# Conditioned two-layer trunk with gated FFNs, recurrent and multi-branch attention mixers

A Trainium2 kernel in Tile, and a series of changes to it. Each change is traced through the code, then its result is given.

The kernel runs a 256-token, 1024-wide trunk whose weight pieces arrive through `Stream`: DMAs fill seven `raw` slots, and ScalarE and VectorE split each piece into a high and a low float32r half so that `mm3` forms a product from three matmuls. Each FFN and mixer accumulates its output projection in PSUM, and the returned steps finish it before `update` folds it into the residual. `mixer1` runs eight attention units; each adds a compressed branch, prepared by `cmp_soft` and `cmp_trans` into `pc`, to two softmax branches, while `filler` interleaves query projections and output steps. Semaphores are derived from the reads and writes of each tile in code order, a slot is claimed at a tile's first write, and blocks under `in_order()` keep TensorE, VectorE and ScalarE in the written order.

## The inputs

The reference program's inputs, by name, type and shape:

~~~text
x: float32 [1, 256, 1024]
c: float32 [1, 1024]
mod_w: float32 [2, 1024, 9216]
mod_b: float32 [2, 9216]
norm_g: float32 [2, 3, 1024]
ffn_w1: float32 [2, 2, 1024, 5632]
ffn_w2: float32 [2, 2, 2816, 1024]
mix0_in_w: float32 [1, 1024, 2560]
lru_conv_w: float32 [1, 4, 512]
lru_conv_b: float32 [1, 512]
lru_wa: float32 [1, 8, 64, 64]
lru_ba: float32 [1, 8, 64]
lru_wx: float32 [1, 8, 64, 64]
lru_bx: float32 [1, 8, 64]
lru_lambda: float32 [1, 512]
mix0_out_w: float32 [1, 1024, 1024]
mix1_in_w: float32 [1, 1024, 1840]
cmp_pos: float32 [1, 2, 32, 64]
cmp_w1: float32 [1, 2, 2048, 128]
cmp_w2: float32 [1, 2, 128, 64]
mix1_out_w: float32 [1, 1024, 1024]
final_norm_g: float32 [1024]
~~~

## The kernel

This version passes the check below. Parts that the changes do not touch are left out, as marked.

~~~python
from contextlib import ExitStack
import numpy as np
import concourse.bass as bass
import concourse.tile as tile
from concourse import mybir
from concourse._compat import with_exitstack
F32 = mybir.dt.float32
F32R = mybir.dt.float32r
BF16 = mybir.dt.bfloat16
ACTF = mybir.ActivationFunctionType
ALU = mybir.AluOpType
AX = mybir.AxisListType
P = 128
D = 1024
KD = 8
S = 256
NFF = 22
EPS = 1e-6
NEG = -1e30
RAW_BUFS = 7
SPL_BUFS = 7
XTRA = 5
HEAD = 6
CST = dict(ident=(0, 128), tri=(128, 256), rot=(384, 128), ropec=(512, 256), ropes=(768, 256),
           cmask=(1024, 32), valid=(1056, 2), vsel=(1058, 512))
NCST = 1570
PRM = dict(ng=(0, 48), fg=(48, 8), mb=(56, 144), cw=(200, 16), cb=(216, 4), ba=(220, 4), bx=(224, 4),
           lam=(228, 4), pos=(232, 32))
NPRM = 264
# ... lines 30 to 38 left out
def o_after(head, j):
    if head > 2 or j > 4:
        return [j - 2]
    return [[], [0], [1, 2]][j - 2]
class Stream:
    def __init__(self, nc, pool, junk, cond, wst, mst, modraw, items, halved):
        self.halved = halved
        self.nc, self.pool, self.junk, self.cond = nc, pool, junk, cond
        self.wst, self.mst, self.modraw = wst, mst, modraw
        self.items = items
        self.dma_ptr = 0
        self.ptr = 0
        self.raw = {}
        self.split = {}
        self.n_free = 0
        self.done_m = set()
    def issue(self):
        while self.dma_ptr < len(self.items) and self.dma_ptr - self.ptr < RAW_BUFS:
            kind, i = self.items[self.dma_ptr]
            t = self.pool.tile([P, 1024], F32, tag="raw", name="raw", bufs=RAW_BUFS)
            self.nc.sync.dma_start(out=t, in_=(self.wst if kind == "w" else self.mst)[i])
            self.raw[self.dma_ptr] = t
            self.dma_ptr += 1
    def step(self):
        nc = self.nc
        if self.ptr >= len(self.items):
            return False
        kind, i = self.items[self.ptr]
        raw = self.raw.pop(self.ptr)
        if kind == "w":
            pool, bufs = self.extra if i in range(SPL_BUFS, SPL_BUFS + XTRA) else (self.pool, SPL_BUFS)
            h = pool.tile([P, 1024], F32R, tag="wh", name="wh", bufs=bufs)
            l = pool.tile([P, 1024], F32R, tag="wl", name="wl", bufs=bufs)
            nc.scalar.activation(out=h, in_=raw, func=ACTF.Copy)
            n = 2 if i in self.halved else 1
            for o in range(0, 1024, 1024 // n):
                cols = slice(o, o + 1024 // n)
                nc.vector.tensor_tensor(out=l[:, cols], in0=raw[:, cols], in1=h.bitcast(F32)[:, cols],
                                        op=ALU.subtract)
            self.split[i] = (h, l)
        else:
            nc.vector.scalar_tensor_tensor(
                out=self.junk, in0=raw, scalar=1.0, in1=self.cond, op0=ALU.mult, op1=ALU.mult,
                accum_out=self.modraw[i // 8][:, i % 8:i % 8 + 1])
            self.done_m.add(i)
        self.ptr += 1
        self.issue()
        return True
    def need(self, i):
        while i not in self.split:
            assert self.step(), "stream blocked"
        return self.split[i]
    def need_m(self, i):
        while i not in self.done_m:
            assert self.step(), "stream blocked"
    def free(self, i):
        assert i == self.n_free
        del self.split[i]
        self.n_free += 1
@with_exitstack
def hybrid_trunk_kernel(ctx: ExitStack, tc: tile.TileContext, xT, c, wst, mst, prm_d, cst_d, wab_d, cw1_d, cw2_d,
                        out_d, n0, n1):
    nc = tc.nc
    V, A, PE, G = nc.vector, nc.scalar, nc.tensor, nc.gpsimd
    const = ctx.enter_context(tc.tile_pool(name="const", bufs=1))
    wp = ctx.enter_context(tc.tile_pool(name="wp", bufs=1))
    tmp = ctx.enter_context(tc.tile_pool(name="tmp", bufs=2))
    accp = ctx.enter_context(tc.tile_pool(name="accp", bufs=2, space=bass.MemoryType.PSUM))
# ... lines 107 to 110 left out
    def banks_for(name, n, n_y):
        banks4.close()
        psq["ps"] = banks4.enter_context(tc.tile_pool(name=name, bufs=n, space=bass.MemoryType.PSUM))
        if n_y:
            psq["y"] = banks4.enter_context(tc.tile_pool(name=name + "y", bufs=n_y, space=bass.MemoryType.PSUM))
    def banks_std():
        banks4.close()
        upper.close()
        psq["ob"] = upper.enter_context(tc.tile_pool(name="accq", bufs=2, space=bass.MemoryType.PSUM))
        banks_for("psp", 4, 0)
    def banks_att():
        banks4.close()
        upper.close()
        pool = banks4.enter_context(tc.tile_pool(name="att", bufs=1, space=bass.MemoryType.PSUM))
        def bank(tag, n):
            return pool.tile([P, n, 512] if n > 1 else [P, 512], F32, tag=tag, name=tag)
        return bank
    banks_std()
    def ps():
        return psq["ps"].tile([P, 512], F32, tag="ps", name="ps")
    def ybank():
        return psq["y"].tile([P, 512], F32, tag="y", name="y")
    def oa():
        return accp.tile([P, 512], F32, tag="oa", name="oa")
    def ob():
        return psq["ob"].tile([P, 512], F32, tag="ob", name="ob")
    def mm(out, lhsT, rhs, start, stop=False):
        PE.matmul(out, lhsT, rhs, start=start, stop=stop, skip_group_check=True)
    def mm3(out, a, b, start, stop=False):
        mm(out, a[0], b[0], start)
        mm(out, a[0], b[1], False)
        mm(out, a[1], b[0], False, stop)
    def move(out, in_):
        nc.sync.dma_start(out=out.bitcast(F32), in_=in_.bitcast(F32))
    def split(h, l, src):
        A.activation(out=h, in_=src, func=ACTF.Copy)
        V.tensor_tensor(out=l, in0=src, in1=h.bitcast(F32), op=ALU.subtract)
    def at(w, k):
        return w[0][:, k * P:(k + 1) * P], w[1][:, k * P:(k + 1) * P]
    prm = const.tile([P, NPRM], F32, name="prm")
    nc.sync.dma_start(out=prm, in_=prm_d)
    cond = const.tile([P, D], F32, name="cond")
    nc.sync.dma_start(out=cond[0:1], in_=c.partition_broadcast(1))
    x = const.tile([P, KD, S], F32, name="x")
    nc.sync.dma_start(out=x, in_=xT)
    cst = const.tile([P, NCST], F32, name="cst")
    def C(name):
        o, n = CST[name]
        return cst[:, o:o + n]
    def PR(name):
        o, n = PRM[name]
        return prm[:, o:o + n]
    junk = const.tile([P, D], BF16, name="junk")
    modraw = [const.tile([P, 8], F32, name=f"modraw{i}") for i in range(18)]
    modv = [const.tile([P, 8], F32, name=f"modv{i}") for i in range(18)]
    HH = const.tile([P, KD, S + 2], F32R, name="HH")
    HL = const.tile([P, KD, S + 2], F32R, name="HL")
    G.memset(HH[:, :, S + 1:S + 2].bitcast(F32), 0.0)
    G.memset(HL[:, :, S + 1:S + 2].bitcast(F32), 0.0)
    ones = const.tile([P, P], F32, name="ones")
    G.memset(ones, 1.0)
    over_d = const.tile([P, 1], F32, name="over_d")
    G.memset(over_d, 1.0 / D)
    epst = const.tile([P, 1], F32, name="epst")
    G.memset(epst, EPS)
    dummy = const.tile([P, 1], F32, name="dummy")
    def hk(k, w=S):
        return HH[:, k, 0:w], HL[:, k, 0:w]
    def in_order():
        return tc.manual_schedule(engines={nc.tensor.engine, nc.vector.engine, nc.scalar.engine})
    def preload(func, after):
        A.activation(out=dummy, in_=after, func=func, scale=0.0, bias=epst)
    nf0, nf = len(ffn_order(HEAD)), len(ffn_order(2))
    base = {}
    off = 0
# ... lines 186 to 188 left out
    def weave(w0, nw, ms, lead, tail):
        out, mi = [], 0
        for q in range(nw):
            out.append(("w", w0 + q))
            want = 0 if q < lead else -(-len(ms) * (q + 1 - lead) // (nw - lead - tail))
            while mi < min(want, len(ms)):
                out.append(("m", ms[mi]))
                mi += 1
        return out
# ... lines 198 to 214 left out
    sp8 = const.tile([P, 4], F32, name="sp8")
    nsp8 = const.tile([P, 4], F32, name="nsp8")
    sp_t = const.tile([P, 6, 4], F32, name="sp_t")
# ... lines 218 to 242 left out
    def mod_chunk(n):
        if n not in made:
            made.add(n)
            for i in range(8 * n, 8 * n + 8):
                st.need_m(i)
            V.tensor_tensor(out=modv[n], in0=modraw[n], in1=PR("mb")[:, 8 * n:8 * n + 8], op=ALU.add)
        return modv[n]
    def gain(l, i, k0=0, k1=KD):
        o = 8 * (3 * l + i)
        return PR("ng")[:, o + k0:o + k1]
    cache = {}
    def params(l, i):
        if (l, i) not in cache:
            a = const.tile([P, 8], F32, name=f"amp{l}{i}")
            V.scalar_tensor_tensor(out=a, in0=mod_chunk(9 * l + 3 * i + 1), scalar=1.0, in1=gain(l, i),
                                   op0=ALU.add, op1=ALU.mult)
            cache[l, i] = a, mod_chunk(9 * l + 3 * i)
        return cache[l, i]
    def gate_of(l, i):
        if ("g", l, i) not in cache:
            g = mod_chunk(9 * l + 3 * i + 2)
            if i != 1:
                h = const.tile([P, 8], F32, name=f"hg{l}{i}")
                V.tensor_scalar(out=h, in0=g, scalar1=0.5, scalar2=None, op0=ALU.mult)
                g = h
            cache["g", l, i] = g
        return cache["g", l, i]
    class Stats:
        def __init__(self):
            self.s = tmp.tile([P, 2 * S], F32, tag="sqs", name="sqs", bufs=1)
            self.f = self.s[:, 0:S]
            self.sq = [None] * 4
        def square(self, b, ds=None):
            if self.sq[b] is None:
                self.sq[b] = tmp.tile([P, 2 * S], F32, tag="sq", name="sq", bufs=4)
            if ds is None:
                A.activation(out=self.sq[b], in_=x[:, 2 * b:2 * b + 2].rearrange("p k t -> p (k t)"),
                             func=ACTF.Square)
            else:
                for d in ds:
                    o = d % 2 * S
                    A.activation(out=self.sq[b][:, o:o + S], in_=x[:, d], func=ACTF.Square)
        def add(self, b):
            V.tensor_tensor(out=self.s, in0=self.sq[0] if b == 1 else self.s, in1=self.sq[b], op=ALU.add)
        def fold(self):
            V.tensor_tensor(out=self.f, in0=self.s[:, 0:S], in1=self.s[:, S:2 * S], op=ALU.add)
        def add_half(self, b, h):
            V.tensor_tensor(out=self.f, in0=self.f, in1=self.sq[b][:, h * S:(h + 1) * S], op=ALU.add)
        def sums(self):
            self.bank = ob()
            for t in range(2):
                mm(self.bank[:, t:t + 1], self.f[:, t * P:(t + 1) * P], over_d, t == 0, t == 1)
        def root(self):
            rt, rs = [tmp.tile([P, 2], F32, tag=t, name=t) for t in ("rt", "rs")]
            A.activation(out=rt, in_=self.bank[:, 0:2], func=ACTF.Sqrt, bias=epst)
            V.reciprocal(out=rs, in_=rt)
            return rs
        def spread(self):
            rs = self.root()
            self.dg = tmp.tile([P, S], F32, tag="t", name="dg", bufs=3)
# ... lines 303 to 305 left out
        def bcast(self):
            mm(self.bank[:, S:2 * S], ones, self.dg, False, True)
            rbs = tmp.tile([P, S], F32, tag="rbs", name="rbs", bufs=1)
            A.activation(out=rbs, in_=self.bank[:, S:2 * S], func=ACTF.Copy)
            return rbs
    def update(d, accs, gate):
        V.scalar_tensor_tensor(out=x[:, d], in0=accs[d // 2][:, d % 2 * S:d % 2 * S + S], scalar=gate[:, d:d + 1],
                               in1=x[:, d], op0=ALU.mult, op1=ALU.add)
    def transition(prev, amp, shift, p0, lag):
        steps, accs, gate, after = prev
        split(HH[:, :, S], HL[:, :, S], shift)
        st.need(p0 + 4)
        ws = [st.need(p0 + q) for q in range(4)]
        sts = Stats()
        banks = []
        def group(k):
            for q in range(4):
                mm3(banks[q][:, 0:S + 2], at(ws[q], k), hk(k, S + 2), k == 0, k == KD - 1)
        def high(d):
            A.activation(out=HH[:, d, 0:S], in_=x[:, d], func=ACTF.Identity, scale=amp[:, d:d + 1])
        def low(d):
            V.scalar_tensor_tensor(out=HL[:, d, 0:S], in0=x[:, d], scalar=amp[:, d:d + 1],
                                   in1=HH[:, d, 0:S].bitcast(F32), op0=ALU.mult, op1=ALU.subtract)
# ... lines 329 to 370 left out
    def make_h(ks, rbs, amp, shift, hook=None):
        ts = {}
        def low(k):
            V.scalar_tensor_tensor(out=HL[:, k, 0:S], in0=ts.pop(k), scalar=shift[:, k:k + 1],
                                   in1=HH[:, k, 0:S].bitcast(F32), op0=ALU.add, op1=ALU.subtract)
        for k in ks:
            t = ts[k] = tmp.tile([P, S], F32, tag="t", name="t", bufs=3)
# ... lines 378 to 384 left out
    def ffn(name, l, i, prev):
# ... lines 386 to 388 left out
        fp = tc.tile_pool(name=f"ffn{name}", bufs=4)
# ... lines 390 to 392 left out
        def finish(j, sa, in1):
            g = pool.tile([P, S], F32, tag="g", name="g", bufs=2)
            in1(g, sa)
            gh = pool.tile([P, S], F32R, tag="gh", name="gh", bufs=HEAD)
            gl = pool.tile([P, S], F32R, tag="gl", name="gl", bufs=HEAD)
            split(gh, gl, g)
            gs[j] = (gh, gl)
        def evac(j, bank):
            s = pool.tile([P, S], F32, tag="s", name="s", bufs=2)
            A.activation(out=s, in_=bank[:, 0:S], func=ACTF.Silu)
            finish(j, s, lambda g, s: V.tensor_tensor(out=g, in0=s, in1=bank[:, S:2 * S], op=ALU.mult))
        def o_tile(j, d):
            if j == 0 and d % 2 == 0:
                accs[d // 2] = oa() if d < 4 else ob()
            mm3(accs[d // 2][:, d % 2 * S:d % 2 * S + S], at(st.need(idx["o", j]), d), gs[j],
                j == 0 and d % 2 == 0, j == NFF - 1)
        def o_all(j):
            for d in range(KD):
                o_tile(j, d)
            st.free(idx["o", j])
            del gs[j]
        def w1(j, half, k, bank):
            mm3(bank[:, half * S:(half + 1) * S], at(st.need(idx["ab"[half], j]), k), hk(k),
                half == 0 and k == 0, k == KD - 1)
        if prev is None:
# ... lines 418 to 429 left out
            amp = const.tile([P, 8], F32, name="amp00")
            shift = modv[0]
            made.update((0, 1))
            extra = tc.tile_pool(name="extra", bufs=1)
# ... lines 434 to 461 left out
        else:
            amp, shift = params(l, i)
            parts = {}
            def load(j):
                ba, bb = banks[2 * j], banks[2 * j + 1]
                ta = pool.tile([P, S], F32, tag="ta", name="ta", bufs=2)
                tb = pool.tile([P, S], F32, tag="tb", name="tb", bufs=2)
                sab = pool.tile([P, 2], F32, tag="sab", name="sab", bufs=2)
# ... lines 470 to 473 left out
                s = pool.tile([P, S], F32, tag="s", name="s", bufs=2)
                A.activation(out=s, in_=ta, func=ACTF.Silu, bias=sab[:, 0:1])
                parts[j] = tb, sab, s
            def gated(j):
                tb, sab, s = parts.pop(j)
                g = pool.tile([P, S], F32, tag="g", name="g", bufs=2)
                V.scalar_tensor_tensor(out=g, in0=tb, scalar=sab[:, 1:2], in1=s, op0=ALU.add, op1=ALU.mult)
                gh = pool.tile([P, S], F32R, tag="gh", name="gh", bufs=HEAD)
                gl = pool.tile([P, S], F32R, tag="gl", name="gl", bufs=HEAD)
# ... lines 483 to 488 left out
                def hook(k):
                    if k == 2:
                        preload(ACTF.Silu, rbs[:, 0:1])
                    if k == 4:
                        load(0)
# ... lines 494 to 522 left out
        def step(b):
            for d in (2 * b, 2 * b + 1):
                o_tile(NFF - 2, d)
                o_tile(NFF - 1, d)
            if b == 3:
                st.free(idx["o", NFF - 2])
                st.free(idx["o", NFF - 1])
                fp.__exit__(None, None, None)
        return [lambda b=b: step(b) for b in range(4)], accs, gate, gs[NFF - 1][0][:, 0:1].bitcast(F32)
    def attention(jobs, ap, filler):
        n = len(jobs)
        state = {}
        def scores(t):
            if jobs[t]["scores"] is None:
                return
            for n, parts in enumerate(jobs[t]["scores"]()):
                nm = ap.tile([P, 2], F32, tag="nm", name="nm", bufs=4)
                p = ap.tile([P, 3 * P], F32, tag="p", name="p", bufs=4)
                for s, o, w, c in ((parts[0], 0, P, 0), (parts[1], P, 2 * P, 1)):
                    V.tensor_tensor_reduce(p[:, o:o + w], s, tri[:, 2 * P - w:2 * P], -1.0, 3.0e38,
                                           ALU.add, ALU.min, nm[:, c:c + 1])
                sm = ap.tile([P, 2], F32, tag="sm", name="sm", bufs=4)
                state[t + n] = (nm, p, sm)
        def exps(t):
            nm, p, sm = state[t]
            for o, w, c in ((0, P, 0), (P, 2 * P, 1)):
                A.activation(out=p[:, o:o + w], in_=p[:, o:o + w], func=ACTF.Exp, scale=-1.0, bias=nm[:, c:c + 1],
                             accum_out=sm[:, c:c + 1])
        def norm(t):
            nm, p, sm = state[t]
            V.reciprocal(out=sm, in_=sm)
            if jobs[t]["gate"] is not None:
                V.tensor_tensor(out=sm, in0=sm, in1=jobs[t]["gate"], op=ALU.mult)
            for o, w, c in ((0, P, 0), (P, 2 * P, 1)):
                V.tensor_scalar(out=p[:, o:o + w], in0=p[:, o:o + w], scalar1=sm[:, c:c + 1], scalar2=None,
                                op0=ALU.mult)
        def trans(t):
# ... lines 560 to 563 left out
            th = ap.tile([P, 3 * P], F32, tag="pt", name="pt", bufs=3)
# ... lines 565 to 589 left out
    def rope(z, ap, rp):
        mm(rp[:, 0:S], C("rot"), z, True, True)
        t1 = ap.tile([P, S], F32, tag="rp1", name="rp1", bufs=1)
        t2 = ap.tile([P, S], F32, tag="rp2", name="rp2", bufs=1)
# ... lines 594 to 597 left out
    def gather(z, q):
        for e in range(2):
            nc.sync.dma_start(out=z[64 * e:64 * e + 64], in_=q[64 * e:64 * e + 16].rearrange("p i t -> p (i t)"))
    def scatter(q, z):
        for e in range(2):
            nc.sync.dma_start(out=q[64 * e:64 * e + 16].rearrange("p i t -> p (i t)"), in_=z[64 * e:64 * e + 64])
    def proj(idx, out, between=()):
        w = st.need(idx)
        for k in range(KD):
# ... lines 607 to 617 left out
    class OutProj:
        def __init__(self, p0, pool, bufs):
            self.p0, self.pool, self.bufs = p0, pool, bufs
            self.y = {}
            self.accs = [None] * 4
            self.todo = []
# ... lines 624 to 631 left out
        def ready(self, k, src):
            self.y[k] = [self.pool.tile([P, S], F32R, tag=t, name=t, bufs=self.bufs) for t in ("yh", "yl")]
            split(*self.y[k], src)
            self.todo += [(k, d) for d in range(KD)]
        def some(self, n):
            while n > 0 and self.todo and self.todo[0][0] != KD - 1:
                self.one(*self.todo.pop(0))
                n -= 1
        def step(self, b):
            if b == 0:
                self.some(100)
            for d in (2 * b, 2 * b + 1):
                self.one(KD - 1, d)
    def mixer0(prev):
# ... lines 646 to 651 left out
        mp_ = tc.tile_pool(name="m0", bufs=1)
        mp = mp_.__enter__()
        op = OutProj(p0 + 20, mp, 6)
        qf = [mp.tile([P, 4, S], F32, name=f"qf{w}") for w in range(2)]
        vp = mp.tile([P, 2, 4, 192], F32, name="vp")
        G.memset(vp[:, :, :, 64:128], 0.0)
        with tc.tile_pool(name="lru", bufs=1) as lp:
            wab = lp.tile([P, 4, 2, P], F32, name="wab")
            nc.sync.dma_start(out=wab, in_=wab_d)
            xc = lp.tile([P, 4, S], F32, name="xc")
            rg = lp.tile([P, 4, S], F32, name="rg")
            ig = lp.tile([P, 4, S], F32, name="ig")
            aa = lp.tile([P, 4, S], F32, name="aa")
            th = lp.tile([P, 4, S], F32, name="th")
            sb = lp.tile([P, 4], F32, name="sb")
            z = [lp.tile([P, S], F32, name=f"z{w}") for w in range(2)]
            side = []
            def drain(budget):
                while side and budget > 0:
                    cost, f = side.pop(0)
                    f()
                    budget -= cost
            def unrope(w):
                scatter(qf[w], rope(z[w], lp, ob()))
            def q_part(t):
                V.tensor_tensor(out=aa[:, t], in0=qb[t][:, 0:S], in1=rbs, op=ALU.mult)
                V.tensor_copy(out=sb[:, t:t + 1], in_=qb[t][:, S:S + 1])
            def q_done(t):
                V.tensor_scalar(out=qf[0][:, t], in0=aa[:, t], scalar1=sb[:, t:t + 1], scalar2=0.125, op0=ALU.add,
                                op1=ALU.mult)
                if t == 3:
                    gather(z[0], qf[0])
# ... lines 684 to 701 left out
            def drive(t):
                A.activation(out=th[:, t:t + 2], in_=th[:, t:t + 2], func=ACTF.Sqrt)
                V.tensor_tensor(out=ig[:, t:t + 2], in0=ig[:, t:t + 2], in1=th[:, t:t + 2], op=ALU.mult)
            def scan(t):
                V.tensor_tensor_scan(rg[:, t], aa[:, t], ig[:, t], 0.0, ALU.mult, ALU.add)
            def x_done(t, bank):
                A.activation(out=th[:, t], in_=bank[:, 0:S], func=ACTF.Copy)
                side.append((1.2, lambda: conv(t, th[:, t])))
            side += [(0.4, lambda t=t: q_part(t)) for t in range(4)]
            side += [(0.3, lambda t=t: q_done(t)) for t in range(4)]
            xb = [oa(), oa()]
            proj2(p0 + 4, p0 + 5, xb[0][:, 0:S], xb[1][:, 0:S])
            for t in range(2):
                x_done(t, xb[t])
            drain(0.8)
            for t in (2, 3):
                b = oa()
                proj(p0 + 4 + t, b[:, 0:S])
                x_done(t, b)
                drain(1.2)
            for i in range(4):
                b = oa()
                proj(p0 + 8 + i, b[:, 0:S])
                A.activation(out=qf[1][:, i], in_=b[:, 0:S], func=ACTF.Copy)
                if i == 3:
                    gather(z[1], qf[1])
                drain(1.2)
            side += [(0, lambda t=t: gates(t)) for t in range(4)]
            side += [(0.8, lambda t=t: decay(t)) for t in range(4)]
            side += [(0.8, lambda t=t: drive(t)) for t in (0, 2)]
            side += [(0.6, lambda t=t: scan(t)) for t in range(4)]
            side.append((0, lambda: preload(ACTF.Gelu_apprx_tanh, rg[:, 3, 0:1])))
            vb = [ps(), ps()]
            for q in range(4):
                wh, wl = st.need(p0 + 12 + q)
                for kk in range(2):
                    k = 2 * q + kk
# ... lines 739 to 754 left out
            for t in range(4):
                b = oa()
                proj(p0 + 16 + t, b[:, 0:S])
                A.activation(out=th[:, t], in_=b[:, 0:S], func=ACTF.Gelu_apprx_tanh)
# ... lines 759 to 762 left out
        ap_ = tc.tile_pool(name="att0", bufs=2)
        ap = ap_.__enter__()
        jobs = []
        cur = {}
        for hd in range(8):
            i, e = hd // 2, hd % 2
            rows = slice(64 * e, 64 * e + 64)
            def ytile(i=i, e=e):
                if e == 0:
                    cur[i] = ybank()
                return cur[i]
            def done(i=i):
                b = cur.pop(i)
                op.ready(4 + i, b[:, 0:S])
            def scores(i=i, rows=rows):
                s = ps()
                q, k = qf[0][rows, i], qf[1][rows, i]
                mm(s[:, 0:P], q[:, 0:P], k[:, 0:P], True, True)
                mm(s[:, P:3 * P], q[:, P:2 * P], k, False, True)
                return [(s[:, 0:P], s[:, P:3 * P])]
            jobs.append(dict(scores=scores,
                             v=lambda kt, i=i, e=e: vp[:, kt, i, 64 * e:64 * e + P],
                             y=ytile, first=e == 0, last=e == 1, gate=None, done=done if e == 1 else None))
        def filler(t):
            op.some(5 if t < 6 else 4)
        banks_for("att0", 3, 1)
        attention(jobs, ap, filler)
        gate = gate_of(0, 1)
        params(0, 2)
        def step(b):
            op.step(b)
            if b == 3:
                ap_.__exit__(None, None, None)
                mp_.__exit__(None, None, None)
                banks_for("psp", 4, 0)
        return [lambda b=b: step(b) for b in range(4)], op.accs, gate, op.y[KD - 1][0][:, 0:1].bitcast(F32)
    def mixer1(prev):
        amp, shift = params(1, 1)
        p0 = base["m1"]
        with in_order():
            banks, rbs = transition(prev, amp, shift, p0, 3)
            make_h(range(KD), rbs, amp, shift)
            st.need(p0 + 6)
        mp_ = tc.tile_pool(name="m1", bufs=1)
        mp = mp_.__enter__()
        qf = [mp.tile([P, 4, S], F32, name=f"nqf{w}") for w in range(2)]
        qr = [mp.tile([P, 4, S], F32, name=f"nqr{w}") for w in range(2)]
        kf = mp.tile([P, 2, S], F32, name="kf")
        vp = mp.tile([P, 2, 2, P], F32, name="nvp")
        gts = mp.tile([P, 2, 48], F32, name="gts")
        kbd = mp.tile([P, 32], F32, name="kbd")
        G.memset(kbd, 0.0)
        vb4 = mp.tile([P, 4, P], F32, name="vb4")
        pc = [mp.tile([P, 2 * P], F32, name=f"pc{w}") for w in range(2)]
        cw2 = mp.tile([P, 2, P], F32, name="cw2")
        zk = mp.tile([P, S], F32, name="zk")
        zq = [mp.tile([P, S], F32, name=f"zq{w}") for w in range(2)]
        hid = [mp.tile([P, 2, 16], F32, name=f"hid{w}") for w in range(2)]
        identb = mp.tile([P, P], BF16, name="identb")
        maskb = mp.tile([P, 2, P], BF16, name="maskb")
# ... lines 823 to 826 left out
        def do_q(i, b):
            w = i // 4
            A.activation(out=qf[w][:, i % 4], in_=b, func=ACTF.Copy, scale=-0.125)
            if i % 4 == 3:
                gather(zq[w], qf[w])
                for e in range(2):
                    rows = slice(64 * e + 16, 64 * e + 64)
                    nc.sync.dma_start(out=qr[w][rows], in_=qf[w][rows])
        def rope_q(w, pool, bank):
            scatter(qr[w], rope(zq[w], pool, bank))
        with tc.tile_pool(name="cmp", bufs=1) as cp:
            cw1 = cp.tile([P, 2, 16, P], F32, name="cw1")
            nc.sync.dma_start(out=cw1, in_=cw1_d)
            m = cp.tile([P, 4, S], F32, name="m")
            sb = cp.tile([P, 4], F32, name="sb")
            kc = cp.tile([P, 2, S], F32, name="kc")
            b0, b1 = oa(), oa()
            proj2(p0 + 4, p0 + 5, b0[:, 0:S], b1[:, 0:S])
            for q in range(4):
                V.tensor_tensor(out=m[:, q], in0=banks[q][:, 0:S], in1=rbs, op=ALU.mult)
                V.tensor_copy(out=sb[:, q:q + 1], in_=banks[q][:, S:S + 1])
                A.activation(out=kc[:, q] if q < 2 else kf[:, q - 2], in_=m[:, q], func=ACTF.Identity,
                             bias=sb[:, q:q + 1])
            for w in range(2):
# ... lines 851 to 853 left out
            kx = cp.tile([P, 2, S], F32, name="kx")
# ... lines 855 to 863 left out
            for i in (2, 3):
                b = oa()
                proj(p0 + 4 + i, b[:, 0:S])
                do_q(i, b[:, 0:S])
            x2 = []
            for w in range(2):
                t = cp.tile([P, 16, 2, 15], F32, name=f"x2{w}")
                pos = PR("pos")[:, 16 * w:16 * w + 16]
                for half in range(2):
                    rows = slice(64 * half, 64 * half + 64)
                    for g in range(2):
                        a = (kc if g == half else kx)[rows, w]
                        src = bass.AP(tensor=a.tensor, offset=a.offset + half,
                                      ap=[list(a.ap[0]), [2, 16], [16, 15]])
                        V.tensor_tensor(out=t[rows, :, g, :], in0=src,
                                        in1=pos[rows].unsqueeze(2).to_broadcast([64, 16, 15]), op=ALU.add)
# ... lines 880 to 884 left out
            def hidden(w, q):
                o = hb[w][:, 0:32].rearrange("p (g c) -> p g c", g=2)[:, :, 0:15]
                for n in (2 * q, 2 * q + 1):
                    mm(o, cw1[:, w, n], x2[w][:, n], n == 0, n == 15)
            vb = [ps(), ps()]
            for q in range(3):
                wh, wl = st.need(p0 + 8 + q)
                for k in range(3 * q, min(3 * q + 3, KD)):
                    sl = slice((k - 3 * q) * 304, (k - 3 * q) * 304 + 304)
# ... lines 894 to 902 left out
                if q == 0:
                    rope_q(0, cp, ob())
            for t in range(2):
                A.activation(out=gts[:, t], in_=vb[t][:, 256:304], func=ACTF.Sigmoid)
# ... lines 907 to 912 left out
        ap_ = tc.tile_pool(name="att1", bufs=2)
        ap = ap_.__enter__()
        scb = {}
        def cmp_scores(i, bank=None):
            w = i // 4
            if bank is not None:
                scb[w] = bank
            for t in range(2):
                c = t * P + 32 * (i % 4)
                mm(scb[w][:, c:c + 32], qf[w][:, i % 4, t * P:(t + 1) * P], kbd, i % 4 == 0 and t == 0, i % 4 == 3)
        def cmp_soft(w):
            sc = ap.tile([P, 2, 8, 16], F32, tag="sc", name="sc", bufs=1)
            sc16 = sc.rearrange("p t h c -> p (t h) c")
            cm = C("cmask").rearrange("p (t c) -> p t c", t=2)
            V.tensor_tensor(out=sc, in0=scb[w][:, 0:2 * P].rearrange("p (t h c) -> p t h c", t=2, h=8),
                            in1=cm.unsqueeze(2).to_broadcast([P, 2, 8, 16]), op=ALU.add)
            nmx = ap.tile([P, 16], F32, tag="cnm", name="cnm", bufs=2)
            V.tensor_reduce(out=nmx, in_=sc16, axis=AX.X, op=ALU.max)
            V.tensor_tensor(out=sc16, in0=sc16, in1=nmx.unsqueeze(2).to_broadcast([P, 16, 16]), op=ALU.subtract)
            A.activation(out=sc, in_=sc, func=ACTF.Exp)
            sm = ap.tile([P, 16], F32, tag="csm", name="csm", bufs=2)
            V.tensor_reduce(out=sm, in_=sc16, axis=AX.X, op=ALU.add)
            V.reciprocal(out=sm, in_=sm)
            for t in range(2):
                v = sm[:, 8 * t:8 * t + 8].rearrange("p (i g) -> p i g", g=2)
                gt = gts[:, t].rearrange("p (g i c) -> p i g c", g=2, c=3)[:, 4 * w:4 * w + 4, :, 0]
                V.tensor_tensor(out=v, in0=v, in1=gt, op=ALU.mult)
            V.tensor_scalar(out=sm[:, 0:8], in0=sm[:, 0:8], scalar1=C("valid")[:, 0:1], scalar2=None, op0=ALU.mult)
            V.tensor_tensor(out=sc16, in0=sc16, in1=sm.unsqueeze(2).to_broadcast([P, 16, 16]), op=ALU.mult)
            return sc
        def cmp_trans(w, sc, bank):
            scf = sc.rearrange("p t h c -> p (t h c)")
            for t in range(2):
                PE.transpose(bank[:, t * P:t * P + P], scf[:, t * P:t * P + P], ident)
            A.activation(out=pc[w], in_=bank[:, 0:2 * P], func=ACTF.Copy)
        bk = ps()
# ... lines 949 to 952 left out
        hid4 = ap.tile([P, 4, 32], F32, name="hid4", bufs=1)
# ... lines 954 to 956 left out
            cmp_scores(i)
        bv = ps()
        mm(bv[:, 0:P], hid4.rearrange("p a c -> p (a c)"), cw2[:, 1], True, True)
        V.tensor_tensor(out=vb4, in0=bv[:, 0:P].unsqueeze(1).to_broadcast([P, 4, P]),
                        in1=C("vsel").rearrange("p (a d) -> p a d", a=4), op=ALU.mult)
        sc0 = cmp_soft(0)
        att = banks_att()
        late = {}
        def q_step(i, k):
            if k == 0:
                late["b"] = oa()
                late["w"] = st.need(p0 + 7 + i)
                st.need(p0 + 8 + i)
            b = late["b"][:, 0:S]
            mm3(b, at(late["w"], k), hk(k), k == 0, k == KD - 1)
            if k == KD - 1:
                st.free(p0 + 7 + i)
                do_q(i, b)
        def soft1():
            late["sc"] = cmp_soft(1)
        def cmp1():
            b = oa()
            for i in range(4, 8):
                cmp_scores(i, b if i == 4 else None)
        y, accs = {}, [None] * 4
        wo = p0 + 15
        PIECES = [(0, 0), (1, 0), (0, 1), (1, 1), (2, 0), (2, 1), (3, 0), (3, 1)]
        def out_step(b, k):
            i = PIECES.index((b, k // 4))
            w = st.need(wo + i)
            if accs[b] is None:
                accs[b] = oa() if b < 2 else ob()
            for d in range(2):
                c = k % 4 * 256 + d * P
                mm3(accs[b][:, d * S:d * S + S], (w[0][:, c:c + P], w[1][:, c:c + P]), y[k], k == 0 and d == 0,
                    k == KD - 1)
            if k % 4 == 3:
                st.free(wo + i)
        todo = [(1, None, lambda i=i, k=k: q_step(i, k)) for i in range(4, 8) for k in range(KD)]
        todo += [(1, None, lambda: rope_q(1, ap, oa())), (2, None, cmp1), (0, None, soft1)]
        outs = [(2, k, lambda b=b, k=k: out_step(b, k)) for k0 in (0, 4) for k in range(k0, k0 + 4) for b in range(2)]
        todo += [(1, None, lambda: cmp_trans(1, late["sc"], oa()))] + outs
        def filler(n):
            while todo and n > 0 and (todo[0][1] is None or todo[0][1] in y):
                cost, _, f = todo.pop(0)
                f()
                n -= cost
        def scores(u, t):
            s = att("s%d" % t, 2)
            q = qr[u // 4][:, u % 4, t * P:(t + 1) * P]
            for g in range(2):
                rows = slice(64 * g, 64 * g + 64)
                o = s[:, g, 0:2 * P * (t + 1)].rearrange("p (b k) -> p b k", b=2)
                if t == 0:
                    mm(o, q[rows], kf[rows, :, 0:P], True)
                else:
                    mm(s[:, g], q[rows], kf[rows].rearrange("p b k -> p (b k)"), True)
            for g in range(2):
                o = s[:, g, 0:2 * P * (t + 1)].rearrange("p (b k) -> p b k", b=2)[:, :, t * P:(t + 1) * P]
                mm(o, identb, maskb, False, True)
            return s
        units = [{} for _ in range(KD)]
        def score(u, t):
            s = units[u]["s", t] = scores(u, t)
            nm = units[u]["nm", t] = ap.tile([P, 2, 2], F32, tag=f"nm{t}", name="nm", bufs=2)
            V.tensor_reduce(out=nm, in_=s[:, :, 0:2 * P * (t + 1)].rearrange("p g (b k) -> p g b k", b=2), axis=AX.X,
                            op=ALU.min)
        def exps(u, t):
            s, nm = units[u].pop(("s", t)), units[u].pop(("nm", t))
            if t == 0:
                units[u]["sm"] = ap.tile([P, 2, 2, 2], F32, tag="sm", name="sm", bufs=2)
            n = P * (t + 1)
            p = units[u]["p", t] = ap.tile([P, 4, n], F32, tag=f"p{t}", name="p", bufs=2)
            for g in range(2):
                for br in range(2):
                    A.activation(out=p[:, 2 * g + br], in_=s[:, g, br * n:br * n + n], func=ACTF.Exp, scale=-1.0,
                                 bias=nm[:, g, br:br + 1], accum_out=units[u]["sm"][:, t, g, br:br + 1])
        def weights(u):
            sm = units[u]["sm"]
            V.reciprocal(out=sm, in_=sm)
            for t in range(2):
                gt = gts[:, t].rearrange("p (g i c) -> p g i c", g=2, c=3)[:, :, u, 1:3]
                V.tensor_tensor(out=sm[:, t], in0=sm[:, t], in1=gt, op=ALU.mult)
        def norm(u, t):
            p, n = units[u]["p", t], P * (t + 1)
            sm = units[u]["sm"][:, t].rearrange("p g b -> p (g b)")
            V.tensor_tensor(out=p, in0=p, in1=sm.unsqueeze(2).to_broadcast([P, 4, n]), op=ALU.mult)
        def turn(u, part):
            if part == 0:
                units[u]["th"] = ap.tile([P, 4, 3, P], F32, tag="th", name="th", bufs=1)
            p = units[u]["p", min(part, 1)]
            o = P if part == 2 else 0
            pt = att("pt", 1)
            for c in range(4):
                PE.transpose(pt[:, c * P:(c + 1) * P], p[:, c, o:o + P], ident)
            src = pt.rearrange("p (c t) -> p c t", c=4)
            if part == 0:
                A.activation(out=units[u]["th"][:, :, part], in_=src, func=ACTF.Copy)
            else:
                V.tensor_copy(out=units[u]["th"][:, :, part], in_=src)
        def values(u):
            th, b = units[u]["th"], att("y", 1)
            mm(b[:, 0:S], vb4[:, u % 4], pc[u // 4], True)
            for br in range(2):
                for kt in range(2):
                    for g in range(2):
                        rows = slice(64 * g, 64 * g + 64)
                        rhs = th[:, 2 * g + br, 0:2].rearrange("p a t -> p (a t)") if kt == 0 else th[:, 2 * g + br, 2]
                        mm(b[rows, kt * P:S], vp[:, kt, br, rows], rhs, False, br == 1 and kt == 1)
            yy = [ap.tile([P, S], F32R, tag=t, name=t, bufs=KD) for t in ("yh", "yl")]
            split(*yy, b[:, 0:S])
            y[u] = yy
            units[u].clear()
        score(0, 0)
        exps(0, 0)
        score(0, 1)
        cmp_trans(0, sc0, att("pt", 1))
        filler(8)
        for u in range(KD):
            more = 1 if u < 3 else 0
            exps(u, 1)
            if u + 1 < KD:
                score(u + 1, 0)
            filler(3 + more)
            weights(u)
            norm(u, 0)
            if u + 1 < KD:
                exps(u + 1, 0)
                score(u + 1, 1)
            turn(u, 0)
            filler(2 + more)
            norm(u, 1)
            turn(u, 1)
            turn(u, 2)
            filler(3 + more)
            values(u)
        gate = gate_of(1, 1)
        params(1, 2)
        banks_std()
        def step(b):
            if b == 0:
                filler(100)
                assert not todo
            if b > 1:
                for k in range(KD):
                    out_step(b, k)
            if b == 3:
                ap_.__exit__(None, None, None)
                mp_.__exit__(None, None, None)
        return [lambda b=b: step(b) for b in range(4)], accs, gate, y[KD - 1][0][:, 0:1].bitcast(F32)
    r = ffn("f00", 0, 0, None)
    r = mixer0(r)
# ... lines 1109 to 1113 left out
    with in_order():
        raw = [wp.tile([P, D], F32, tag="raw", name="raw", bufs=RAW_BUFS) for _ in range(4)]
        xg = [raw[d // 4][:, d % 4 * S:d % 4 * S + S] for d in range(KD)]
        o = raw[2:]
        pt = {}
        def scaled(d):
            V.tensor_scalar(out=xg[d], in0=x[:, d], scalar1=PR("fg")[:, d:d + 1], scalar2=None, op0=ALU.mult)
        def turned(d):
            for t in range(2):
                if d % 4 == 0:
                    pt[t, d // 4] = ps()
                c = d % 4 * P
                PE.transpose(pt[t, d // 4][:, c:c + P], xg[d][:, t * P:(t + 1) * P], ident)
        preload(ACTF.Sqrt, after)
        for b in range(4):
# ... lines 1129 to 1149 left out
        for t, h in ((0, 0), (0, 1), (1, 0), (1, 1)):
            cols = slice(512 * h, 512 * h + 512)
            if t == 0:
                V.tensor_scalar(out=o[t][:, cols], in0=pt[t, h], scalar1=rs[:, t:t + 1], scalar2=None, op0=ALU.mult)
            else:
                A.activation(out=o[t][:, cols], in_=pt[t, h], func=ACTF.Copy, scale=rs[:, t:t + 1])
            (nc.sync if t == 0 else nc.scalar).dma_start(out=out_d[t * P:(t + 1) * P, cols], in_=o[t][:, cols])
def _cols(w):
    n = w.shape[1] // P
    return w.reshape(KD, P, n, P).transpose(2, 1, 0, 3).reshape(n, P, KD * P)
def _ffn_pieces(w1, w2, head):
    ab = _cols(w1)
    o = w2.reshape(NFF, P, D)
    pick = {"a": ab[:NFF], "b": ab[NFF:], "o": o}
    return [pick[kind][j] for kind, j in ffn_order(head)]
def _percol(v):
    return v.reshape(-1, P).T
def _constants():
    cst = np.zeros((P, NCST), np.float32)
    def put(name, a):
        o, n = CST[name]
        cst[:, o:o + n] = a.reshape(P, n)
# ... lines 1172 to 1196 left out
def _layout(i):
# ... lines 1198 to 1208 left out
    for n in range(3):
        t = tok[3 * n:3 * n + 3]
        tp[n, :, :304 * len(t)] = t.transpose(1, 0, 2).reshape(P, -1)
    ow = f["mix1_out_w"][0].reshape(2, 8, 64, D).transpose(1, 0, 2, 3).reshape(D, D)
    qt = list(_cols(q))
# ... lines 1214 to 1220 left out
    def put(name, a):
        o, n = PRM[name]
        prm[:, o:o + n] = a.reshape(P, n)
# ... lines 1224 to 1239 left out
    arrays = dict(
# ... lines 1241 to 1244 left out
        prm=prm, cst=_constants(), wab=wab, cw1=cw1, cw2=cw2)
    return {k: np.ascontiguousarray(v) for k, v in arrays.items()}, len(p_m0), len(p_m1)
def kernel(**inputs):
    import concourse.bacc as _bacc
# ... lines 1249 to 1251 left out
    args = [nc.dram_tensor(k, a.shape, mybir.dt.from_np(a.dtype), kind="ExternalInput").ap()
            for k, a in arrays.items()]
    args.append(nc.dram_tensor("out", (S, D), F32, kind="ExternalOutput").ap())
    with tile.TileContext(nc) as tc:
        hybrid_trunk_kernel(tc, *args, n0, n1)
    r = _run(nc, [arrays], core_ids=[0])
    return np.asarray(r.results[0]["out"]).reshape(1, S, D)
~~~

## The check

Each version is built for the chip and then run in the instruction-level simulator with its race detector on. The run must end, and the outputs must be finite and agree with the reference within bounds. A version can fail by a data race (a PSUM bank conflict among them), a semaphore race, a deadlock, NaN or inf, wrong values, a read of memory that it has not written, or a refusal by the build. The simulator fills memory that was never written with NaN and refuses most reads of bytes that still belong to an earlier tile. Tile gives a tile its slot at its first write; tiles of one tag take their slots in the order in which the code first writes them, while other ready work may be reordered; a deadlock over slots is found when the kernel is built.

## Change 1, to the kernel above

~~~diff
--- before.py
+++ after.py
@@ -50,7 +50,6 @@
         self.ptr = 0
         self.raw = {}
         self.split = {}
-        self.n_free = 0
         self.done_m = set()
     def issue(self):
         while self.dma_ptr < len(self.items) and self.dma_ptr - self.ptr < RAW_BUFS:
@@ -92,9 +91,7 @@
         while i not in self.done_m:
             assert self.step(), "stream blocked"
     def free(self, i):
-        assert i == self.n_free
         del self.split[i]
-        self.n_free += 1
 @with_exitstack
 def hybrid_trunk_kernel(ctx: ExitStack, tc: tile.TileContext, xT, c, wst, mst, prm_d, cst_d, wab_d, cw1_d, cw2_d,
                         out_d, n0, n1):
@@ -992,15 +989,6 @@
                     k == KD - 1)
             if k % 4 == 3:
                 st.free(wo + i)
-        todo = [(1, None, lambda i=i, k=k: q_step(i, k)) for i in range(4, 8) for k in range(KD)]
-        todo += [(1, None, lambda: rope_q(1, ap, oa())), (2, None, cmp1), (0, None, soft1)]
-        outs = [(2, k, lambda b=b, k=k: out_step(b, k)) for k0 in (0, 4) for k in range(k0, k0 + 4) for b in range(2)]
-        todo += [(1, None, lambda: cmp_trans(1, late["sc"], oa()))] + outs
-        def filler(n):
-            while todo and n > 0 and (todo[0][1] is None or todo[0][1] in y):
-                cost, _, f = todo.pop(0)
-                f()
-                n -= cost
         def scores(u, t):
             s = att("s%d" % t, 2)
             q = qr[u // 4][:, u % 4, t * P:(t + 1) * P]
@@ -1067,38 +1055,56 @@
             split(*yy, b[:, 0:S])
             y[u] = yy
             units[u].clear()
-        score(0, 0)
-        exps(0, 0)
-        score(0, 1)
-        cmp_trans(0, sc0, att("pt", 1))
-        filler(8)
-        for u in range(KD):
-            more = 1 if u < 3 else 0
-            exps(u, 1)
-            if u + 1 < KD:
-                score(u + 1, 0)
-            filler(3 + more)
-            weights(u)
-            norm(u, 0)
-            if u + 1 < KD:
-                exps(u + 1, 0)
-                score(u + 1, 1)
-            turn(u, 0)
-            filler(2 + more)
-            norm(u, 1)
-            turn(u, 1)
-            turn(u, 2)
-            filler(3 + more)
-            values(u)
+        qs = [lambda i=i, k=k: q_step(i, k) for i in range(4, 8) for k in range(KD)]
+        def o(b, k):
+            return lambda: out_step(b, k)
+        between = [qs[0:14], qs[14:24], qs[24:32] + [o(0, 0)], [lambda: rope_q(1, ap, oa()), o(0, 1), cmp1, soft1],
+                   [o(1, 0), o(1, 1), o(0, 2), o(1, 2), lambda: cmp_trans(1, late["sc"], att("pt", 1))]]
+        between += [[o(0, k), o(1, k)] for k in range(3, 7)]
+        ahead = [2, 3, 5, 5, 5, 7, 7, 8, 8]
+        with in_order():
+            st.need(p0 + 12)
+            cmp_trans(0, sc0, att("pt", 1))
+            for u in range(KD + 1):
+                jobs = between[u]
+                n = len(jobs)
+                parts = [jobs[:n // 3], jobs[n // 3:2 * n // 3], jobs[2 * n // 3:]]
+                def fill(part):
+                    for f in parts[part]:
+                        f()
+                if u < KD:
+                    score(u, 0)
+                if u > 0:
+                    turn(u - 1, 0)
+                if u < KD:
+                    exps(u, 0)
+                    score(u, 1)
+                if u > 0:
+                    turn(u - 1, 1)
+                if u < KD:
+                    exps(u, 1)
+                fill(0)
+                if u > 0:
+                    turn(u - 1, 2)
+                fill(1)
+                st.need(p0 + 11 + ahead[u])
+                if u < KD:
+                    weights(u)
+                    norm(u, 0)
+                    norm(u, 1)
+                if u > 0:
+                    values(u - 1)
+                fill(2)
+            banks_std()
+            for k in range(4):
+                out_step(2, k)
         gate = gate_of(1, 1)
         params(1, 2)
-        banks_std()
         def step(b):
-            if b == 0:
-                filler(100)
-                assert not todo
-            if b > 1:
-                for k in range(KD):
+            if b < 2:
+                out_step(b, KD - 1)
+            else:
+                for k in range(4 if b == 2 else 0, KD):
                     out_step(b, k)
             if b == 3:
                 ap_.__exit__(None, None, None)
~~~

The attention loop of `mixer1` is rewritten as a fixed schedule under `in_order()`, with `values` one unit late and `banks_std()` inside, and `Stream.free` loses its order assertion. Two things are to be checked: whether the `wh` and `wl` slots come free in an order that the in-order engines can wait for, and whether each `y[k]` and `pc[w]` is written before `out_step` or `values` reads it.

Query pieces p0+11 to p0+14 are freed after their eighth `q_step`, p0+15 after `out_step(0, 3)`, p0+16 after `out_step(1, 3)`. `out_step(2, 3)` frees p0+19 ahead of 17 and 18, the order the old assertion refused. `free` itself only deletes a dictionary entry; a slot returns after its last matmul. When 13 is split, 12 and 13 are live; then 13, 14; then 14, 15, 16; then 16, 17, 18; then 17, 18, 19. Three of `SPL_BUFS = 7` at most, so every split inside the block waits only on matmuls written earlier; the next `transition` finds 17 and 18 still live, as it does in the kernel above.

`values(u - 1)` runs in iteration `u` before `fill(2)`, so `y[k]` exists from iteration k+1. `o(0, 0)` runs in iteration 2, `o(0, 1)` in 3, both `k = 2` jobs in 4, and `between[5]` to `between[8]` use `k = 3` to `6`. `out_step(b, KD - 1)` waits for `step`, after iteration 8.

`pc[0]` is copied before the loop. `pc[1]` comes from `fill(2)` of iteration 4 and is read by `values(4)` in iteration 5; its bank is `pt`, so `accs[0]` and `accs[1]` can keep both `oa` slots.

Verdict: it passes the check.

Result: the version passed the check.

## Change 2, to the kernel above

~~~diff
--- before.py
+++ after.py
@@ -1077,18 +1077,18 @@
             exps(u, 1)
             if u + 1 < KD:
                 score(u + 1, 0)
-            filler(3 + more)
+            filler(3)
             weights(u)
             norm(u, 0)
             if u + 1 < KD:
                 exps(u + 1, 0)
                 score(u + 1, 1)
             turn(u, 0)
-            filler(2 + more)
+            filler(2)
             norm(u, 1)
             turn(u, 1)
             turn(u, 2)
-            filler(3 + more)
+            filler(3)
             values(u)
         gate = gate_of(1, 1)
         params(1, 2)
~~~

The three `filler` calls in the unit loop lose the extra `more`, so the first three units take fewer items from `todo`. Two things are to be checked: whether `cmp_trans(1, ...)` has written `pc[1]` before `values(4)` reads it, and whether `rope_q(1, ...)` has scattered into `qr[1]` before `score(4, 0)` reads it.

`filler(8)` runs before the loop, and each of the first three units now takes 3 + 2 + 3 = 8 units of cost. Entries 1 to 32 of `todo` are `q_step` calls of cost 1, so 8 + 3 × 8 = 32 uses up exactly these by the end of unit 2. In unit 3, `filler(3)` runs `rope_q(1, ...)` and `cmp1`, and `filler(2)` runs `soft1`, `cmp_trans(1, ...)` and one output step. `pc[1]` is thus written in unit 3, before `values(4)` in unit 4.

Unit 3 calls `score(u + 1, 0)`, that is `score(4, 0)`, ahead of its first `filler`. Its matmuls read `qr[1][:, 0, 0:P]` on rows 0 to 63 and 64 to 127. The last `do_q` has sent rows 16 to 63 and 80 to 127; rows 0 to 15 and 64 to 79 come only from `scatter` in `rope_q(1, ...)`, entry 33.

No write of those rows precedes the matmul in code order, so it has nothing to wait for, and the scatter is ordered behind the read. The matmul takes as query data bytes that no instruction has yet written through this tile. A chip would compute with stale contents.

Verdict: it reads memory that it has not written, or goes out of bounds.

Result: the version read memory that it had not written, or went out of bounds.

~~~text
RuntimeError: Attempt to read data for sbuf tensor nqr1_8993 (id: 1333) accessed memory that's potentially conflicting with
  - gh_8550 (line 396, id: 1265)
  - gh_8655 (line 396, id: 1280)
~~~

## Change 3, on top of change 1

~~~diff
--- before.py
+++ after.py
@@ -963,7 +963,6 @@
             if k == 0:
                 late["b"] = oa()
                 late["w"] = st.need(p0 + 7 + i)
-                st.need(p0 + 8 + i)
             b = late["b"][:, 0:S]
             mm3(b, at(late["w"], k), hk(k), k == 0, k == KD - 1)
             if k == KD - 1:
~~~

The call `st.need(p0 + 8 + i)`, which asked for the next weight piece at the start of each query projection, is removed from `q_step`. Two things are to be checked: whether the remaining `st.need` calls split each piece before its `mm3` reads it, and whether the order of splits and frees on the `wh` and `wl` slots under `in_order()` leaves no engine waiting on itself.

`st.need(p0 + 12)` at the head of the block makes sure that pieces 11 and 12, counted from `p0`, are split. Iteration 0 runs all of the first projection on 11 and starts the second on 12 in `fill(1)`; the `ahead` line then asks for 13. Iteration 1 starts the third projection in `fill(0)` on 13, and its `ahead` line asks for 14. Iteration 2 starts the fourth in `fill(0)` on 14, and `ahead` splits 15 and 16 before `o(0, 0)` runs in `fill(2)`. Besides, `late["w"] = st.need(p0 + 7 + i)` itself steps the stream until its pair exists.

At the split of 13, only 12 and 13 are live, since 11 was freed in `fill(1)`. At 14, 13 and 14 are live. At 16, 14 to 16 are live; at 18, 16 to 18, because `o(0, 3)` has freed 15; at 19, 17 to 19.

Three live pairs against `SPL_BUFS = 7` leave each split a slot whose last matmul is written earlier. ScalarE and VectorE wait on earlier matmuls, TensorE on earlier splits, and no such wait points forward inside the block, so no circle forms there.

Verdict: it passes the check.

Result: the version passed the check.

## Change 4, on top of change 3

~~~diff
--- before.py
+++ after.py
@@ -927,6 +927,9 @@
             V.tensor_reduce(out=nmx, in_=sc16, axis=AX.X, op=ALU.max)
             V.tensor_tensor(out=sc16, in0=sc16, in1=nmx.unsqueeze(2).to_broadcast([P, 16, 16]), op=ALU.subtract)
             A.activation(out=sc, in_=sc, func=ACTF.Exp)
+            return sc
+        def cmp_norm(w, sc):
+            sc16 = sc.rearrange("p t h c -> p (t h) c")
             sm = ap.tile([P, 16], F32, tag="csm", name="csm", bufs=2)
             V.tensor_reduce(out=sm, in_=sc16, axis=AX.X, op=ALU.add)
             V.reciprocal(out=sm, in_=sm)
@@ -936,7 +939,6 @@
                 V.tensor_tensor(out=v, in0=v, in1=gt, op=ALU.mult)
             V.tensor_scalar(out=sm[:, 0:8], in0=sm[:, 0:8], scalar1=C("valid")[:, 0:1], scalar2=None, op0=ALU.mult)
             V.tensor_tensor(out=sc16, in0=sc16, in1=sm.unsqueeze(2).to_broadcast([P, 16, 16]), op=ALU.mult)
-            return sc
         def cmp_trans(w, sc, bank):
             scf = sc.rearrange("p t h c -> p (t h c)")
             for t in range(2):
@@ -1058,7 +1060,7 @@
         def o(b, k):
             return lambda: out_step(b, k)
         between = [qs[0:14], qs[14:24], qs[24:32] + [o(0, 0)], [lambda: rope_q(1, ap, oa()), o(0, 1), cmp1, soft1],
-                   [o(1, 0), o(1, 1), o(0, 2), o(1, 2), lambda: cmp_trans(1, late["sc"], att("pt", 1))]]
+                   [o(1, 0), lambda: cmp_norm(1, late["sc"]), o(1, 1), o(0, 2), o(1, 2), lambda: cmp_trans(1, late["sc"], att("pt", 1))]]
         between += [[o(0, k), o(1, k)] for k in range(3, 7)]
         ahead = [2, 3, 5, 5, 5, 7, 7, 8, 8]
         with in_order():
~~~

The normalising half of `cmp_soft` moves into `cmp_norm`, and a job that calls `cmp_norm(1, late["sc"])` is added to `between[4]`. Two things are to be checked: whether `cmp_norm(1, ...)` runs after `soft1` and before `cmp_trans(1, ...)`, and whether `sc0` is normalised and gated by the time `cmp_trans(0, ...)` copies it into `pc[0]`.

`between[4]` now has six jobs, so `fill(0)` runs `o(1, 0)` and the `cmp_norm` job, `fill(1)` runs `o(1, 1)` and `o(0, 2)`, and `fill(2)` runs `o(1, 2)` and `cmp_trans(1, ...)`. `soft1` is the last job of `between[3]`, one iteration earlier. The lambda reads `late["sc"]` when it runs, so the second half is normalised between its exponential and its transposes. `pc[1]` is right.

For the first half, `sc0 = cmp_soft(0)` now receives `sc` right after `A.activation(out=sc, in_=sc, func=ACTF.Exp)`. Inside `in_order()`, `cmp_trans(0, sc0, att("pt", 1))` transposes exactly that tile and copies it into `pc[0]`. The row sum, reciprocal, `gts` gate and `C("valid")` factor live in `cmp_norm`, whose one job is for `w = 1`.

`values(u)` for units 0 to 3 runs `mm(b[:, 0:S], vb4[:, u % 4], pc[u // 4], True)` with `pc[0]`. Their compressed term enters undivided and ungated, finite but wrong, so `y[0]` to `y[3]` and then the output have wrong values.

Verdict: it gives wrong values.

Result: the version gave wrong values.

~~~text
output 0 (1, 256, 1024): relative error 4.105e-01 (under 2e-2 is asked for); farthest at (0, 7, 783): 4.860673427581787 for -1.5254427194595337
~~~

## Change 5, on top of change 3

~~~diff
--- before.py
+++ after.py
@@ -927,6 +927,9 @@
             V.tensor_reduce(out=nmx, in_=sc16, axis=AX.X, op=ALU.max)
             V.tensor_tensor(out=sc16, in0=sc16, in1=nmx.unsqueeze(2).to_broadcast([P, 16, 16]), op=ALU.subtract)
             A.activation(out=sc, in_=sc, func=ACTF.Exp)
+            return sc
+        def cmp_norm(w, sc):
+            sc16 = sc.rearrange("p t h c -> p (t h) c")
             sm = ap.tile([P, 16], F32, tag="csm", name="csm", bufs=2)
             V.tensor_reduce(out=sm, in_=sc16, axis=AX.X, op=ALU.add)
             V.reciprocal(out=sm, in_=sm)
@@ -936,7 +939,6 @@
                 V.tensor_tensor(out=v, in0=v, in1=gt, op=ALU.mult)
             V.tensor_scalar(out=sm[:, 0:8], in0=sm[:, 0:8], scalar1=C("valid")[:, 0:1], scalar2=None, op0=ALU.mult)
             V.tensor_tensor(out=sc16, in0=sc16, in1=sm.unsqueeze(2).to_broadcast([P, 16, 16]), op=ALU.mult)
-            return sc
         def cmp_trans(w, sc, bank):
             scf = sc.rearrange("p t h c -> p (t h c)")
             for t in range(2):
@@ -957,6 +959,7 @@
         V.tensor_tensor(out=vb4, in0=bv[:, 0:P].unsqueeze(1).to_broadcast([P, 4, P]),
                         in1=C("vsel").rearrange("p (a d) -> p a d", a=4), op=ALU.mult)
         sc0 = cmp_soft(0)
+        cmp_norm(0, sc0)
         att = banks_att()
         late = {}
         def q_step(i, k):
@@ -988,6 +991,15 @@
                     k == KD - 1)
             if k % 4 == 3:
                 st.free(wo + i)
+        todo = [(1, None, lambda i=i, k=k: q_step(i, k)) for i in range(4, 8) for k in range(KD)]
+        todo += [(1, None, lambda: rope_q(1, ap, oa())), (2, None, cmp1), (0, None, soft1)]
+        outs = [(2, k, lambda b=b, k=k: out_step(b, k)) for k0 in (0, 4) for k in range(k0, k0 + 4) for b in range(2)]
+        todo += [(1, None, lambda: cmp_trans(1, late["sc"], oa()))] + outs
+        def filler(n):
+            while todo and n > 0 and (todo[0][1] is None or todo[0][1] in y):
+                cost, _, f = todo.pop(0)
+                f()
+                n -= cost
         def scores(u, t):
             s = att("s%d" % t, 2)
             q = qr[u // 4][:, u % 4, t * P:(t + 1) * P]
@@ -1058,7 +1070,7 @@
         def o(b, k):
             return lambda: out_step(b, k)
         between = [qs[0:14], qs[14:24], qs[24:32] + [o(0, 0)], [lambda: rope_q(1, ap, oa()), o(0, 1), cmp1, soft1],
-                   [o(1, 0), o(1, 1), o(0, 2), o(1, 2), lambda: cmp_trans(1, late["sc"], att("pt", 1))]]
+                   [o(1, 0), lambda: cmp_norm(1, late["sc"]), o(1, 1), o(0, 2), o(1, 2), lambda: cmp_trans(1, late["sc"], att("pt", 1))]]
         between += [[o(0, k), o(1, k)] for k in range(3, 7)]
         ahead = [2, 3, 5, 5, 5, 7, 7, 8, 8]
         with in_order():
~~~

`cmp_soft` is split into itself and `cmp_norm`, which is called for `sc0` and from a job in `between[4]`, and definitions of `todo`, `outs` and `filler` are added. Two things are to be checked: whether both halves of `sc` pass through `cmp_norm` before their `cmp_trans`, and whether the added definitions issue no instruction and claim no tile or piece beyond those of the `between` schedule.

`cmp_norm(0, sc0)` stands directly behind `sc0 = cmp_soft(0)`, and `cmp_trans(0, sc0, att("pt", 1))` comes after it, inside the `in_order()` block. For the second half, `soft1` is the last job of `between[3]`. In `between[4]` the `cmp_norm` job has index 1 of six and runs in `fill(0)`; `cmp_trans(1, ...)` has index 5 and runs in `fill(2)`. `cmp_norm` writes `sc16`, a view of the same tile, so the missing return value changes nothing, and the transposes depend on that VectorE write. `values(4)` reads `pc[1]` an iteration later.

The added `todo` and `outs` hold tuples whose third member is a lambda or a function name. Every `q_step`, `out_step`, `oa()` and `cmp_trans` in them sits inside a lambda body, so building the lists runs none of them. `def filler(n)` likewise only binds a name.

The loop executes `for f in parts[part]`, with `parts` cut from `between[u]`, and `step(b)` calls `out_step` directly. The added definitions therefore contribute no instruction, PSUM tile or weight piece.

Verdict: it passes the check.

Result: the version passed the check.

## Change 6, on top of change 3

~~~diff
--- before.py
+++ after.py
@@ -927,6 +927,9 @@
             V.tensor_reduce(out=nmx, in_=sc16, axis=AX.X, op=ALU.max)
             V.tensor_tensor(out=sc16, in0=sc16, in1=nmx.unsqueeze(2).to_broadcast([P, 16, 16]), op=ALU.subtract)
             A.activation(out=sc, in_=sc, func=ACTF.Exp)
+            return sc
+        def cmp_norm(w, sc):
+            sc16 = sc.rearrange("p t h c -> p (t h) c")
             sm = ap.tile([P, 16], F32, tag="csm", name="csm", bufs=2)
             V.tensor_reduce(out=sm, in_=sc16, axis=AX.X, op=ALU.add)
             V.reciprocal(out=sm, in_=sm)
@@ -936,7 +939,6 @@
                 V.tensor_tensor(out=v, in0=v, in1=gt, op=ALU.mult)
             V.tensor_scalar(out=sm[:, 0:8], in0=sm[:, 0:8], scalar1=C("valid")[:, 0:1], scalar2=None, op0=ALU.mult)
             V.tensor_tensor(out=sc16, in0=sc16, in1=sm.unsqueeze(2).to_broadcast([P, 16, 16]), op=ALU.mult)
-            return sc
         def cmp_trans(w, sc, bank):
             scf = sc.rearrange("p t h c -> p (t h c)")
             for t in range(2):
@@ -957,6 +959,7 @@
         V.tensor_tensor(out=vb4, in0=bv[:, 0:P].unsqueeze(1).to_broadcast([P, 4, P]),
                         in1=C("vsel").rearrange("p (a d) -> p a d", a=4), op=ALU.mult)
         sc0 = cmp_soft(0)
+        cmp_norm(0, sc0)
         att = banks_att()
         late = {}
         def q_step(i, k):
@@ -1058,7 +1061,7 @@
         def o(b, k):
             return lambda: out_step(b, k)
         between = [qs[0:14], qs[14:24], qs[24:32] + [o(0, 0)], [lambda: rope_q(1, ap, oa()), o(0, 1), cmp1, soft1],
-                   [o(1, 0), o(1, 1), o(0, 2), o(1, 2), lambda: cmp_trans(1, late["sc"], att("pt", 1))]]
+                   [o(1, 0), lambda: cmp_norm(1, late["sc"]), o(1, 1), o(0, 2), o(1, 2), lambda: cmp_trans(1, late["sc"], att("pt", 1))]]
         between += [[o(0, k), o(1, k)] for k in range(3, 7)]
         ahead = [2, 3, 5, 5, 5, 7, 7, 8, 8]
         with in_order():
~~~

The normalising half of `cmp_soft` becomes `cmp_norm`, called at once for `sc0` and, for the second half, from a new job in `between[4]`. Two things are to be checked: whether `late["sc"]` keeps the single `sc` slot from `soft1` through `cmp_norm` to `cmp_trans`, and whether the six jobs of `between[4]`, divided anew over the `fill` parts, keep every producer ahead of its reader.

The tag `sc` has `bufs=1`. `sc0` is written by `cmp_soft(0)`, normalised in place by `cmp_norm(0, sc0)`, and read for the last time by the transposes of `cmp_trans(0, ...)` ahead of the loop. `soft1`, the last job of iteration 3, then writes the second `sc` into that slot and stores it in `late["sc"]`. The `cmp_norm` job and `cmp_trans(1, ...)` both fetch `late["sc"]` when they run, so the same tile is normalised and then transposed. Its `csm` tile has two slots for two calls.

Six jobs give `fill(0)` = `o(1, 0)`, `cmp_norm`; `fill(1)` = `o(1, 1)`, `o(0, 2)`; `fill(2)` = `o(1, 2)`, `cmp_trans(1, ...)`. `y[0]`, `y[1]` and `y[2]` come from `values` in iterations 1, 2 and 3, all earlier.

`o(1, 0)` takes an `oa` slot beside `accs[0]`; the `cmp1` bank there was last read by the first `tensor_tensor` of `cmp_soft(1)`, in iteration 3, and `cmp_norm` works in SBUF. `pc[1]` is written in iteration 4, and `values(4)` reads it in iteration 5.

Verdict: it passes the check.

Result: the version passed the check.
